# A change to a kernel

A Trainium2 kernel in raw Bass. Each change is traced through the code before it is run; then its result is given, and at the end why.

## The inputs

From the reference program:

~~~python
D_MODEL = 1024
BATCH = 1
SEQ = 1024
DEPTH = 2
DEC_BATCH = 8
DEC_SEQ = 16
PAST_LEN = 1024
CHUNK = 64
Q_BLOCK = 128
N_A = DEPTH // 2
N_B = DEPTH - N_A
A_HEADS = D_MODEL // 128
A_HEAD_DIM = 64
A_V_DIM = 2 * A_HEAD_DIM
A_QK = A_HEADS * 2 * A_HEAD_DIM
A_V = A_HEADS * A_V_DIM
B_HEADS = D_MODEL // 64
B_HEAD_DIM = 64
B_QK = B_HEADS * B_HEAD_DIM
D_FF = 4 * D_MODEL
ROPE_THETA = 10000.0
EPS = 1e-6
NEG = -1e30
kernel_name = 'yoco_diffattn_fox_stream_step'
_drawn_inputs = setup_inputs
def setup_inputs(seed: int = 0) -> dict:
    key = jax.random.key(seed)
    ks = jax.random.split(key, 32)
    f32 = jnp.float32
    D = D_MODEL
    def nrm(k, shape, scale):
        return jax.random.normal(k, shape, f32) * scale
    x_prompt = nrm(ks[0], (BATCH, SEQ, D), 1.0)
    x_sample = nrm(ks[1], (DEC_BATCH, DEC_SEQ, D), 1.0)
    cache_a_k = nrm(ks[2], (N_A, DEC_BATCH, PAST_LEN, 2 * A_HEADS, A_HEAD_DIM), 1.0)
    cache_a_v = nrm(ks[3], (N_A, DEC_BATCH, PAST_LEN, A_HEADS, A_V_DIM), 1.0)
    cache_b_k = nrm(ks[4], (DEC_BATCH, PAST_LEN, B_HEADS, B_HEAD_DIM), 1.0)
    cache_b_v = nrm(ks[5], (DEC_BATCH, PAST_LEN, B_HEADS, B_HEAD_DIM), 1.0)
    cache_b_logf = jax.nn.log_sigmoid(
        jax.random.uniform(ks[6], (DEC_BATCH, PAST_LEN, B_HEADS), f32, 1.0, 5.0)
        + nrm(ks[7], (DEC_BATCH, PAST_LEN, B_HEADS), 1.0))
    norm_attn = 1.0 + nrm(ks[8], (DEPTH, D), 0.02)
    norm_mlp = 1.0 + nrm(ks[9], (DEPTH, D), 0.02)
    w_qkv_a = nrm(ks[10], (N_A, D, 2 * A_QK + A_V), D ** -0.5)
    lambda_q1 = nrm(ks[11], (N_A, A_HEAD_DIM), 0.1)
    lambda_k1 = nrm(ks[12], (N_A, A_HEAD_DIM), 0.1)
    lambda_q2 = nrm(ks[13], (N_A, A_HEAD_DIM), 0.1)
    lambda_k2 = nrm(ks[14], (N_A, A_HEAD_DIM), 0.1)
    subln_a = 1.0 + nrm(ks[15], (N_A, A_V_DIM), 0.02)
    w_o_a = nrm(ks[16], (N_A, A_V, D), A_V ** -0.5)
    norm_kv = 1.0 + nrm(ks[17], (D,), 0.02)
    w_kvf = nrm(ks[18], (D, 2 * B_QK + B_HEADS), D ** -0.5)
    b_f = jax.random.uniform(ks[19], (B_HEADS,), f32, 1.0, 5.0)
    w_q_b = nrm(ks[20], (N_B, D, B_QK), D ** -0.5)
    w_o_b = nrm(ks[21], (N_B, B_QK, D), B_QK ** -0.5)
    w_up = nrm(ks[22], (DEPTH, D, D_FF), D ** -0.5)
    w_down = nrm(ks[23], (DEPTH, D_FF, D), D_FF ** -0.5)
    norm_final = 1.0 + nrm(ks[24], (D,), 0.02)
    return {'x_prompt': x_prompt, 'x_sample': x_sample,
            'cache_a_k': cache_a_k, 'cache_a_v': cache_a_v,
            'cache_b_k': cache_b_k, 'cache_b_v': cache_b_v, 'cache_b_logf': cache_b_logf,
            'norm_attn': norm_attn, 'norm_mlp': norm_mlp, 'w_qkv_a': w_qkv_a,
            'lambda_q1': lambda_q1, 'lambda_k1': lambda_k1, 'lambda_q2': lambda_q2, 'lambda_k2': lambda_k2,
            'subln_a': subln_a, 'w_o_a': w_o_a, 'norm_kv': norm_kv, 'w_kvf': w_kvf, 'b_f': b_f,
            'w_q_b': w_q_b, 'w_o_b': w_o_b, 'w_up': w_up, 'w_down': w_down, 'norm_final': norm_final}
def setup_inputs(seed=0):
    import zlib
    import numpy as np
    out = dict(_drawn_inputs(seed))
    spreads = {}
    factors = {'subln_a': 3.915,
     'norm_kv': 22.489,
     'norm_final': 23.312,
     'norm_mlp': 4.727,
     'cache_b_k': 8.0,
     'cache_b_v': 8.0,
     'cache_b_logf': 8.0}
    for name, (base, spread) in spreads.items():
        noise = np.random.default_rng([zlib.crc32(name.encode()), seed]).standard_normal(out[name].shape)
        drawn = base * np.exp(spread * noise) if base else spread * noise
        out[name] = __import__('jax').numpy.asarray(drawn.astype(out[name].dtype))
    for name, factor in factors.items():
        out[name] = (out[name] * factor).astype(out[name].dtype)
    return out
~~~

## The kernel

This version passes the check below. Parts that the changes do not touch are left out, as marked.

~~~python
from contextlib import ExitStack
import numpy as np
import concourse.bass as bass
from concourse import mybir
F32 = mybir.dt.float32
F32R = mybir.dt.float32r
ALU = mybir.AluOpType
ACT = mybir.ActivationFunctionType
AX = mybir.AxisListType.X
P = 128
D = 1024
KT = D // P
SEQ = 1024
RT = SEQ // P + 1
ROWS = RT * P
NB, NQ = 8, 16
PAST = 1024
CT = PAST // P
NKEY = PAST + P
# ... lines 20 to 23 left out
QS = 64.0 ** -0.5
# ... lines 25 to 35 left out
NHSEL = 16 * 128 + 2 * 128
# ... lines 37 to 71 left out
class Core:
    def __init__(self, nc, ctx, hsel):
        self.nc, self.hsel, self.sems = nc, hsel, []
# ... lines 75 to 93 left out
    def sb(name, shape, dt=F32):
        return ctx.enter_context(nc.sbuf_tensor(f"{tag}_{name}", shape, dt))
# ... lines 96 to 102 left out
def start_phase(nc, core, x_prompt, x_sample, table, lams):
    with ExitStack() as ctx:
        sb, ps, sem = scope(core, ctx, "st")
# ... lines 106 to 109 left out
        s_load, s_dot, s_exp, s_v = sem("load"), sem("dot"), sem("exp"), sem("v")
# ... lines 111 to 120 left out
        def _(act):
            act.wait_ge(s_dot, 2)
            act.activation(ex[:], dots[:], ACT.Exp).then_inc(s_exp, 1)
        @block.vector
        def _(dve):
            dve.wait_ge(s_load, 16 * (5 + RT))
            for i in range(2):
                if i:
                    dve.wait_ge(s_dot, 1)
                dve.tensor_tensor_reduce(prod[:], lv[:, 2 * i, :], lv[:, 2 * i + 1, :], 1.0, 0.0,
                                         ALU.mult, ALU.add, dots[:, i:i + 1]).then_inc(s_dot, 1)
            dve.wait_ge(s_exp, 1)
            dve.tensor_tensor(core.neglam[:], ex[:, 1:2], ex[:, 0:1], ALU.subtract).then_inc(s_v, 1)
# ... lines 134 to 136 left out
            dve.tensor_scalar(core.lamcol[:], core.const[:, C_LAM + 1:C_LAM + 2], core.neglam[:, 0:1], -1.0,
                              ALU.mult, ALU.mult).then_inc(s_v, 1)
# ... lines 139 to 141 left out
class Norm:
    def __init__(self, core, sb, ps, sem, tag, kind, gain, src=None, buffers=2):
        self.core, self.kind, self.gain_src, self.src = core, kind, gain, src
# ... lines 145 to 174 left out
    def scalar(self, act, r):
# ... lines 176 to 181 left out
        if self.own_rows:
            self.buffer_free(act, r)
            act.activation(self.buffer(r), self.core.h[:, r, :], ACT.Square,
                           accum_out=self.stat[:, r, 0:1]).then_inc(self.s_sq, 1)
# ... lines 186 to 197 left out
    def high(self, act, r):
        if self.kind == "final":
            return
        for g in range(2):
            act.wait_ge(self.s_tp, 2 * r + g + 1)
            act.activation(self.core.xt_hi[:, 4 * g:4 * g + 4, r * P:(r + 1) * P], self.bank[g][:],
                           ACT.Copy).then_inc(self.s_hi, 1)
    def vector(self, dve, r):
# ... lines 206 to 228 left out
        if self.own_rows:
            dve.scalar_tensor_tensor(x, self.core.h[:, r, :], self.rstd[:, r, 0:1], self.gain[:], ALU.mult,
                                     ALU.mult).then_inc(self.s_xn, 1)
        else:
            own(dve.tensor_tensor(xh, xh, self.rstd[:, r, :].unsqueeze(2).to_broadcast([P, 8, P]), ALU.mult))
            dve.tensor_tensor(xh, xh, self.gain[:].unsqueeze(1).to_broadcast([P, 8, P]),
                              ALU.mult).then_inc(self.s_xn, 1)
    def low(self, dve, r):
        if self.kind == "final":
            return
        for g in range(2):
            dve.wait_ge(self.s_hi, 2 * r + g + 1)
            hi = self.core.xt_hi[:, 4 * g:4 * g + 4, r * P:(r + 1) * P]
            dve.tensor_tensor(self.core.xt_lo[:, 4 * g:4 * g + 4, r * P:(r + 1) * P], self.bank[g][:],
                              hi.bitcast(F32), ALU.subtract).then_inc(self.s_lo, 1)
# ... lines 244 to 264 left out
def dense_phase(nc, core, tag, kind, gain, src, pieces, forget=None, following=None):
    with ExitStack() as ctx:
        sb, ps, sem = scope(core, ctx, tag)
# ... lines 268 to 289 left out
        s_st = [sem("store0"), sem("store1")]
# ... lines 291 to 334 left out
        def _(pool):
            if forget:
# ... lines 337 to 339 left out
                pool.tensor_tensor(flo[:], fraw[:], fhi[:].bitcast(F32), ALU.subtract).then_inc(s_fw, 1)
            for n in range(PARTS * len(pieces)):
                k, slot = n % PARTS * KP, n // PARTS % 2
                pool.wait_ge(s_whi, n + 1)
                pool.tensor_tensor(wlo[:, slot, k:k + KP, :], raw[:, n % 2], whi[:, slot, k:k + KP, :].bitcast(F32),
                                   ALU.subtract).then_inc(s_wlo, 1)
# ... lines 346 to 383 left out
        def _(dve):
            rotations = [0]
            def forget_values():
# ... lines 387 to 390 left out
                dve.tensor_scalar(u[:], z[:], -1.0, None, ALU.mult).then_inc(s_fv, 1)
# ... lines 392 to 402 left out
                dve.tensor_tensor(t[:], t[:], e[:], ALU.mult).then_inc(s_fv, 1)
                dve.reciprocal(m[:], u[:]).then_inc(s_fv, 1)
                dve.wait_ge(s_fv, 10)
                dve.tensor_tensor(t[:], t[:], m[:], ALU.mult).then_inc(s_fv, 1)
                dve.tensor_scalar(z[:], z[:], 0.0, None, ALU.min).then_inc(s_fv, 1)
                dve.wait_ge(s_fv, 12)
                dve.tensor_tensor(z[:], z[:], t[:], ALU.subtract).then_inc(s_fv, 1)
            def out_rows(n, r, do, dst):
# ... lines 411 to 416 left out
                if n >= 2:
                    dve.wait_ge(s_st[n % 2], 16 * (n // 2))
# ... lines 419 to 428 left out
                dve.tensor_tensor(tcv, v, cos, ALU.mult).then_inc(s_rot, 1)
                dve.tensor_tensor(tsv, v, sin, ALU.mult).then_inc(s_rot, 1)
# ... lines 431 to 433 left out
                dve.tensor_tensor(ov[:, :, 0, :], tcv[:, :, 0, :], tsv[:, :, 1, :], ALU.subtract).then_inc(s_rot, 1)
# ... lines 435 to 451 left out
        def _(act):
            def weight_highs(piece):
                if piece >= 2:
                    act.wait_ge(s_mm, RT * (piece - 1))
                for n in range(PARTS * piece, PARTS * (piece + 1)):
                    k = n % PARTS * KP
                    act.wait_ge(s_raw[n % 2], 16 * (n // 2 + 1))
                    act.activation(whi[:, piece % 2, k:k + KP, :], raw[:, n % 2], ACT.Copy).then_inc(s_whi, 1)
            def forget_values():
                act.wait_ge(s_fv, 3)
                act.activation(e[:], t[:], ACT.Exp).then_inc(s_fa, 1)
# ... lines 463 to 468 left out
            for i, group in enumerate(passes):
                def body(r):
# ... lines 471 to 473 left out
                    if stores:
                        prompt, sample, d0 = pieces[i][3]
                        act.wait_ge(s_ev, n + 1)
                        act.dma_start(rows_of(prompt, sample, r)[:, d0:d0 + HALF],
                                      ob[:, n % 2, :]).then_inc(s_st[n % 2], 16)
# ... lines 479 to 491 left out
            if stores:
                for k in range(2):
                    act.wait_ge(s_st[k], 16 * ((NT - k + 1) // 2))
            if forget:
                act.wait_ge(s_fo, 32)
def mlp_phase(nc, core, tag, w_up, w_down, following, y_rows=None):
    with ExitStack() as ctx:
        sb, ps, sem = scope(core, ctx, tag)
# ... lines 500 to 515 left out
        def _(sp):
            nxt.sync(sp)
            with sp.Fori(0, STEPS) as i:
                sp.wait_ge(s_ul, i + 1)
                sp.dma_start(up_raw[:], w_up[:, bass.ts(i, FC)].rearrange("(k p) n -> p k n", p=P)).then_inc(s_ur, 16)
                sp.wait_ge(s_dl, i + 1)
                sp.dma_start(dn_raw[:], w_down[bass.ts(i, FC), :].rearrange("(k p) n -> p k n", p=P)).then_inc(s_dr, 16)
# ... lines 523 to 525 left out
        def _(pool):
            pool.sem_inc(s_ul, 1)
            pool.sem_inc(s_dl, 1)
            with pool.Fori(0, STEPS) as i:
                pool.wait_ge(s_uh, i + 1)
                pool.tensor_tensor(up_lo[:], up_raw[:], up_hi[:].bitcast(F32), ALU.subtract).then_inc(s_ul, 1)
                pool.wait_ge(s_dh, i + 1)
                pool.tensor_tensor(dn_lo[:], dn_raw[:], dn_hi[:].bitcast(F32), ALU.subtract).then_inc(s_dl, 1)
# ... lines 534 to 570 left out
        def _(act):
            act.sem_inc(s_sq, 2)
            def up_high(i):
                act.wait_ge(s_ur, i * 16 + 16)
                act.wait_ge(s_um, i * NU + 1)
                act.activation(up_hi[:], up_raw[:], ACT.Copy).then_inc(s_uh, 1)
            def step(i):
                act.wait_ge(s_dr, i * 16 + 16)
                act.wait_ge(s_dm, i * ND + 1)
                act.activation(dn_hi[:], dn_raw[:], ACT.Copy).then_inc(s_dh, 1)
                for n in range(NU):
# ... lines 582 to 586 left out
                    act.activation(hid_hi[:, f, g * GW:(g + 1) * GW], sq[:, n % 2, :], ACT.Copy).then_inc(s_hh, 1)
# ... lines 588 to 597 left out
        def _(dve):
            def step(i, last=False):
                def square(n):
                    dve.wait_ge(s_ue, i * NU + n + 1)
                    dve.tensor_tensor(sq[:, n % 2, :], rl[:, n % 2, :], rl[:, n % 2, :], ALU.mult).then_inc(s_sq, 1)
                def low(n):
# ... lines 604 to 606 left out
                    dve.tensor_tensor(hid_lo[:, f, g * GW:(g + 1) * GW], sq[:, n % 2, :], hi,
                                      ALU.subtract).then_inc(s_hl, 1)
# ... lines 609 to 623 left out
def prompt_attention(nc, core, tag, fox, q_rows, k_rows, v_rows, logf, cum, o_rows):
    with ExitStack() as ctx:
        sb, ps, sem = scope(core, ctx, tag)
        QT, PAIRS, TURNS = SEQ // P, 8, 4
# ... lines 628 to 632 left out
        pr = sb("probs", [P, 2, 2, SEQ])
        wT = sb("wT", [P, 2, NM, SEQ])
        ost = sb("o_rows", [P, 2, QT, P])
        nmx, dsum, rinv, fac = (sb(n, [P, 2 * QT]) for n in ("neg_max", "row_sum", "inv_sum", "factor"))
# ... lines 637 to 643 left out
        s_kd, s_qd, s_t, s_kh, s_s, s_nm, s_e, s_f, s_w, s_pv, s_oe, s_of, s_c = (
            sem(x) for x in ("kd", "qd", "t", "kh", "s", "nm", "exp", "fac", "w", "pv", "oe", "of", "c"))
        s_vd, s_te, s_od = ([sem(f"{n}{b}") for b in range(2)] for n in ("vd", "te", "od"))
        if fox:
# ... lines 648 to 650 left out
            s_lf, s_cv, s_cd, s_qb = sem("lf"), sem("cv"), sem("cd"), sem("qb")
# ... lines 652 to 679 left out
        def _(sp):
            def load_k(p):
                v = k_rows[0:SEQ, bass.ts(p, P)].rearrange("(t p) e -> p t e", p=P)
                for m in range(2):
                    for dup in range(2):
                        sp.dma_start(kd[:, :, m, dup, :], v[:, :, m * 64:m * 64 + 64]).then_inc(s_kd, 16)
# ... lines 686 to 690 left out
            def load_v(p, par):
                sp.dma_start(vr[:, par], v_rows[0:SEQ, bass.ts(p, P)].rearrange(
                    "(t p) e -> p t e", p=P)).then_inc(s_vd[par], 16)
# ... lines 694 to 697 left out
            if fox:
                sp.dma_start(lf[:], logf.rearrange("(r p) h -> p r h", p=P)).then_inc(s_lf, 16)
# ... lines 700 to 703 left out
            if fox:
                sp.wait_ge(s_cv, 11)
                sp.dma_start(cum[:], cp[:].bitcast(F32)).then_inc(s_cd, 16)
                sp.wait_ge(s_cd, 16)
# ... lines 708 to 726 left out
        def _(pool):
# ... lines 728 to 730 left out
            def store(it, par):
                pool.wait_ge(s_oe, it * (2 * QT) + (QT * (par + 1) + 1))
                pool.dma_start(o_rows[0:SEQ, bass.ts(it * 2 + par, P)].rearrange("(t p) e -> p t e", p=P),
# ... lines 734 to 742 left out
        def _(pe):
            for s, n in ((s_te[0], 1), (s_te[1], 1), (s_ke, 1), (s_e, 2), (s_oe, 1), (s_of, 2)):
                pe.sem_inc(s, n)
            if fox:
                pe.wait_ge(s_lf, 16)
                for t in range(QT):
                    ins = pe.transpose(S[0][0:16, t // 4, (t % 4) * P:(t % 4 + 1) * P], lf[:, t, :], core.ident)
                ins.then_inc(s_cv, 1)
# ... lines 751 to 760 left out
            def scores(turn, s, m):
# ... lines 762 to 769 left out
                pe.wait_ge(s_e, it * 32 + (2 * s + m + 1))
# ... lines 771 to 782 left out
            def weights(turn, s, m):
                n0, it = turn.w[s, m], turn.it
                if fox:
                    pe.wait_ge(s_e, it * 32 + (2 * s + m + 3))
                else:
                    pe.wait_ge(s_w, it * (2 * QT) + (s + 1))
                for x, (k0, cnt) in enumerate(groups[s]):
                    b = (n0 + x) % 2
                    pe.wait_ge(s_te[b], turn.fills(n0 + x) + 1)
                    for y in range(cnt):
                        ins = pe.transpose(T[b][:, y * P:(y + 1) * P], pr[:, s % 2, m, (k0 + y) * P:(k0 + y + 1) * P],
                                           core.ident)
                    ins.then_inc(s_t, 1)
            def values(turn, s, m):
                t, par, it = tiles[s], s // QT, turn.it
                if m == 0:
                    pe.wait_ge(s_oe, it * (2 * QT) + (s + 1))
                if s % QT == 0 and m == 0:
                    pe.wait_ge(s_vd[par], it * 16 + 16)
                n0 = turn.w[s, m]
                out = O[:, 64 * m:64 * m + 64] if fox else O[:]
                for x, (k0, cnt) in enumerate(groups[s]):
                    pe.wait_ge(s_te[(n0 + x) % 2], turn.fills(n0 + x) + 2)
                    for k in range(k0, k0 + cnt):
                        v = vr[:, par, k, 64 * m:64 * m + 64] if fox else vr[:, par, k, :]
                        ins = pe.matmul(out, wT[:, s % 2, m, k * P:(k + 1) * P], v, start=k == 0, stop=k == t)
                ins.then_inc(s_pv, 1)
            def run(turn):
                for s in range(2 * QT):
                    for m in range(2):
# ... lines 813 to 816 left out
                        if fox or m:
                            if s:
                                values(turn, s - 1, m if fox else 0)
                            weights(turn, s, m if fox else 0)
                for m in range(NM):
                    values(turn, 2 * QT - 1, m)
# ... lines 823 to 825 left out
            if fox:
                pe.wait_ge(s_cv, 11)
# ... lines 828 to 834 left out
        def kq_high(eng, j, done, par, bank=K):
            keys, m, t0 = kq_parts(j)
            eng.wait_ge(s_kt, done + 1)
            if fox and not keys:
                eng.activation(q2b[0:64, par, m, t0 * P:t0 * P + HALF], bank[0:64, :], ACT.Copy,
                               scale=QS).then_inc(s_qb, 1)
            eng.activation((khi if keys else q2)[:, par, m, t0 * P:t0 * P + HALF], bank[:], ACT.Copy,
                           scale=1.0 if keys else QS).then_inc(s_kh, 1)
        def kq_low(eng, j, done, par, bank=K):
# ... lines 844 to 846 left out
            if keys:
                rows = slice(0, 64) if fox else slice(0, P)
                ins = eng.tensor_tensor(klo[rows, par, m, cols], bank[rows, :], khi[rows, par, m, cols].bitcast(F32),
                                        ALU.subtract)
            else:
                q = q2[64:P, par, m, cols]
                ins = eng.scalar_tensor_tensor(q, bank[64:P, :], QS, q.bitcast(F32), ALU.mult, ALU.subtract)
            ins.then_inc(s_ke, 1)
        def weights_out(eng, copy, turn, s, m, mine):
            for x, (k0, cnt) in enumerate(groups[s]):
                n = turn.w[s, m] + x
                if mine(n):
                    eng.wait_ge(s_t, turn.units(n) + 1)
                    copy(wT[:, s % 2, m, k0 * P:(k0 + cnt) * P], T[n % 2][:, 0:cnt * P]).then_inc(s_te[n % 2], 1)
        @block.scalar
        def _(act):
            def exp(turn, s, m):
                n, col = (tiles[s % (2 * QT)] + 1) * P, 2 * (s % QT) + m
                act.wait_ge(s_nm, turn.it * 32 + (2 * s + m + 1))
                act.activation(pr[:, s % 2, m, 0:n], S[m][:].rearrange("p a b -> p (a b)")[:, 0:n], ACT.Exp,
                               bias=nmx[:, col:col + 1], accum_out=dsum[:, col:col + 1]).then_inc(s_e, 1)
            def copy(o, x):
                return act.activation(o, x, ACT.Copy)
            def run(turn):
                for s in range(2 * QT):
                    for m in range(2):
                        for j in turn.kq_of(s, m):
                            kq_high(act, j, turn.it * 16 + (8 + j), (j // 8 + 1) % 2)
                        if turn.has_next(s):
                            exp(turn, s + 1, m)
                        if fox or m:
                            weights_out(act, copy, turn, s, m if fox else 0, lambda n: not fox or n % 2 == 0)
            for j in range(8):
                kq_high(act, j, j, 0, FIRST[j % 2])
            exp(Turn(0), 0, 0)
            exp(Turn(0), 0, 1)
# ... lines 883 to 886 left out
        def _(dve):
            if fox:
                k_one, q_one = (core.const[64:P, C_AUX + x:C_AUX + x + 1].to_broadcast([64, 4 * SEQ]) for x in range(2))
                dve.tensor_copy(klo[64:P].rearrange("p a b c -> p (a b c)"), k_one).then_inc(s_c, 1)
                dve.tensor_copy(q2b[64:P].rearrange("p a b c -> p (a b c)"), q_one).then_inc(s_c, 1)
            def cumulate():
                zero = pr[0:16, 0, 0, :]
                dve.memset(zero, 0.0).then_inc(s_cv, 1)
                dve.wait_ge(s_cv, 2)
                dve.tensor_copy(c[:], S[0][0:16, :, :].rearrange("p a b -> p (a b)")).then_inc(s_cv, 1)
                dve.wait_ge(s_cv, 3)
                dve.tensor_tensor_scan(c[:], c[:], zero, 0.0, ALU.add, ALU.add).then_inc(s_cv, 1)
                dve.wait_ge(s_cv, 4)
                dve.tensor_copy(cp[:, 2, :], c[:]).then_inc(s_cv, 1)
                dve.wait_ge(s_cv, 5)
                dve.tensor_tensor(cp[:, 3, :], c[:], cp[:, 2, :].bitcast(F32), ALU.subtract).then_inc(s_cv, 1)
                dve.wait_ge(s_cv, 6)
                dve.tensor_scalar(cp[:, 0, :], cp[:, 2, :].bitcast(F32), -1.0, None, ALU.mult).then_inc(s_cv, 1)
                dve.tensor_scalar(cp[:, 1, :], cp[:, 3, :].bitcast(F32), -1.0, None, ALU.mult).then_inc(s_cv, 1)
                dve.wait_ge(s_cv, 8)
                dve.wait_ge(s_c, 4)
                dve.memset(zero, 0.0).then_inc(s_cv, 3)
            def maximum(turn, s, m):
                n, col = (tiles[s % (2 * QT)] + 1) * P, 2 * (s % QT) + m
                dve.wait_ge(s_s, turn.it * 32 + (2 * s + m + 1))
                dve.tensor_reduce(nmx[:, col:col + 1], S[m][:].rearrange("p a b -> p (a b)")[:, 0:n],
                                  AX, ALU.max, negate=True).then_inc(s_nm, 1)
            def combine(turn, s):
                d = s % QT
                dve.wait_ge(s_e, turn.it * 32 + (2 * s + 4))
# ... lines 917 to 921 left out
                dve.tensor_scalar(fac[:, d:d + 1], dsum[:, 2 * d:2 * d + 1], rinv[:, 2 * d + 1:2 * d + 2],
                                  core.neglam[:, 0:1], ALU.mult, ALU.mult).then_inc(s_f, 1)
                dve.wait_ge(s_f, turn.it * (4 * QT) + (2 * s + 2))
                dve.scalar_tensor_tensor(pr[:, s % 2, 0, 0:n], pr[:, s % 2, 1, 0:n], fac[:, d:d + 1],
                                         pr[:, s % 2, 0, 0:n], ALU.mult, ALU.add).then_inc(s_w, 1)
            def outputs(turn, s):
                t, d, par, it = tiles[s], s % QT, s // QT, turn.it
                dve.wait_ge(s_pv, it * (2 * QT * NM) + (s + 1) * NM)
                if d == 0:
                    dve.wait_ge(s_of, it * 2 + (par + 1))
                if fox:
                    dve.wait_ge(s_f, it * (2 * QT) + (s + 1))
                    dve.tensor_tensor(ost[:, par, t, :].rearrange("p (s e) -> p s e", s=2),
                                      O[:].rearrange("p (s e) -> p s e", s=2),
                                      rinv[:, 2 * d:2 * d + 2].unsqueeze(2).to_broadcast([P, 2, 64]),
                                      ALU.mult).then_inc(s_oe, 1)
                else:
                    dve.tensor_scalar(ost[:, par, t, :], O[:], rinv[:, 2 * d:2 * d + 1], None,
                                      ALU.mult).then_inc(s_oe, 1)
            def run(turn):
                for s in range(2 * QT):
                    for m in range(2):
                        if turn.has_next(s):
                            maximum(turn, s + 1, m)
# ... lines 946 to 951 left out
                    if s:
                        outputs(turn, s - 1)
                outputs(turn, 2 * QT - 1)
# ... lines 955 to 958 left out
            maximum(Turn(0), 0, 0)
            maximum(Turn(0), 0, 1)
# ... lines 961 to 963 left out
def decode_attention(nc, core, tag, fox, q_rows, k_new, v_new, k_cache, v_cache, logf_new, logf_cache, cum, o_rows):
    with ExitStack() as ctx:
        sb, ps, sem = scope(core, ctx, tag)
        KR = VR = 4
        kr, vr = sb("k_tiles", [P, KR, D]), sb("v_tiles", [P, VR, D])
        nr, vn = sb("new_rows", [P, 2, D]), sb("v_new", [P, D])
        nT = sb("new_T", [P, 2, KT, P])
        qbd = sb("q_diag", [P, KT, 32])
        kT = sb("kT", [P, 2, KT, P])
        sc = sb("scores", [P, 2, NKEY])
        pr = sb("probs", [P, 2, NKEY])
# ... lines 975 to 981 stand in the diff
        OB = [ps(f"ob{x}", [P, P]) for x in range(2)]
        s_new, s_nt, s_ne, s_qb, s_ktr, s_qk, s_sm, s_mx, s_nm, s_e, s_cf, s_ptr, s_pv, s_oe, s_sel, s_st = (
            sem(x) for x in ("new", "nt", "ne", "qb", "ktr", "qk", "sm", "mx", "nm", "exp", "cf", "ptr", "pv", "oe",
                             "sel", "st"))
        s_kd, s_vd = [sem(f"kd{x}") for x in range(KR)], [sem(f"vd{x}") for x in range(VR)]
        s_ke, s_se, s_pe = ([sem(f"{n}{x}") for x in range(2)] for n in ("ke", "se", "pe"))
        s_oo = sem("oo")
        if fox:
            lf = sb("logf", [P, CT, P])
            lfn, lbd = sb("logf_new", [P, 16]), sb("logf_diag", [P, P])
# ... lines 992 to 1017 stand in the diff
                    .then_inc(s_kd[t % KR], 16)
            def load_v(b, t):
                sp.wait_ge(s_pv, b * (CT + 1) + (t + 2 if t >= VR else t + 1))
                sp.dma_start(vr[:, t % VR, :], v_cache[bass.ds(b * CT + t, 1)].rearrange("a p n -> (a p) n"))\
                    .then_inc(s_vd[t % VR], 16)
# ... lines 1023 to 1031 stand in the diff
        @block.gpsimd
        def _(pool):
            pool.memset(qbd[:], 0.0).then_inc(s_qb, 1)
            pool.wait_ge(s_qb, 1)
            pool.wait_ge(s_ne, 4)
            with pool.Fori(0, NB) as b:
                pool.wait_ge(s_sm, b + 1)
                for m in range(2):
                    rows = slice(64 * m, 64 * m + 64)
                    pool.tensor_copy(qbd[rows, :, 16 * m:16 * m + 16], nT[rows, 0, :, bass.ts(b, NQ)]).then_inc(s_qb, 1)
        @block.tensor
        def _(pe):
            for s, n in ((s_ktr, 2 * KR), (s_qk, 2), (s_pv, VR + 1), (s_sm, 1), (s_e, 1),
                         (s_sel, 1), (s_ptr, 1), (s_cf, 1), (s_ke[0], 1), (s_ke[1], 1), (s_se[0], 1),
                         (s_se[1], 1), (s_pe[0], 1), (s_pe[1], 1), (s_oe, 1), (s_oo, 1)):
                pe.sem_inc(s, n)
            pe.wait_ge(s_new, 32)
            for x in range(2):
                for g in range(2):
                    if x:
                        pe.wait_ge(s_ne, g + 1)
                    for c_ in range(4):
# ... lines 1054 to 1060 stand in the diff
                ins.then_inc(s_ct, 1)
# ... lines 1062 to 1069 stand in the diff
                for g in range(2):
                    pe.wait_ge(s_ke[g], b * CT + t + 1)
                    for c_ in range(4):
                        ins = pe.transpose(KB[g][:, c_, :], kr[:, t % KR, (4 * g + c_) * P:(4 * g + c_ + 1) * P],
                                           core.ident)
                    ins.then_inc(s_ktr, 1)
            def scores(b, t):
                pair = t // 2
                bank, use = pair % 2, pair // 2
                if t % 2 == 0:
                    pe.wait_ge(s_se[bank], b * SU[bank] + use + 1)
                if t == 0:
                    pe.wait_ge(s_qb, b * 2 + 3)
                if t < CT:
                    for g in range(2):
                        pe.wait_ge(s_ke[g], b * CT + t + 2)
                for g in range(2):
                    out = SB[bank][:, t % 2, g, :]
                    for j in range(4):
                        k = kT[:, t % 2, 4 * g + j, :] if t < CT else nT[:, 1, 4 * g + j, :]
                        ins = pe.matmul(out[32 * j:32 * j + 32, :], qbd[:, 4 * g + j, :], k,
                                        start=True, stop=not fox and t < CT, skip_group_check=True)
                    if t == CT:
# ... lines 1093 to 1099 stand in the diff
                bank, use = pair % 2, pair // 2
                pe.wait_ge(s_pe[bank], b * PU[bank] + use + 1)
                if pair == 0:
                    pe.wait_ge(s_e, b * 2 + 3)
                for t in range(2 * pair, min(2 * pair + 2, CT + 1)):
                    for g in range(2):
                        ins = pe.transpose(PB[bank][:, t % 2, g, :], pr[:, g, t * P:(t + 1) * P], core.ident)
                ins.then_inc(s_ptr, 1)
            def values(b, t):
                pair = t // 2
                if t == 0:
                    pe.wait_ge(s_oe, b + 1)
                    pe.wait_ge(s_st, 16)
                if t % 2 == 0:
                    pe.wait_ge(s_pe[pair % 2], b * PU[pair % 2] + pair // 2 + 2)
                if t < CT:
                    pe.wait_ge(s_vd[t % VR], b * 32 + 16 * (t // VR + 1))
                for g in range(2):
                    for j in range(4):
                        cols = slice((4 * g + j) * P, (4 * g + j + 1) * P)
                        v = vr[:, t % VR, cols] if t < CT else vn[:, cols]
                        ins = pe.matmul(OB[g][32 * j:32 * j + 32, :], pT[:, t, g, 32 * j:32 * j + 32], v,
                                        start=t == 0, stop=t == CT)
                ins.then_inc(s_pv, 1)
# ... lines 1124 to 1134 left out
                                                start=True, stop=True)
                        else:
                            c0 = C_SELA + j * 16
                            ins = pe.matmul(out[0:16, j * P:(j + 1) * P], core.const[:, c0:c0 + 16], obd[:, g, :],
                                            start=True, stop=True)
                    ins.then_inc(s_sel, 1)
# ... lines 1141 to 1163 stand in the diff
                eng.wait_ge(s_ktr, b * 16 + (2 * t + half + 1 + 2 * KR))
                eng.wait_ge(s_qk, b * CT + t + 1)
                copy(kT[:, t % 2, 4 * half:4 * half + 4, :], KB[half][:]).then_inc(s_ke[half], 1)
            def scores(b, pair):
                if pair % 2 != half:
                    return
                n = 2 if pair < CT // 2 else 1
                if n == 2:
                    eng.wait_ge(s_qk, b * CT + 2 * pair + 2 + 2)
                else:
                    eng.wait_ge(s_sm, b + 2)
                if pair < 2:
                    eng.wait_ge(s_e, b * 2 + 1)
                dst = sc[:, :, 2 * pair * P:(2 * pair + n) * P].rearrange("p g (t k) -> p t g k", t=n)
                for x in range(n):
                    ins = copy(dst[:, x], SB[half][:, x])
                ins.then_inc(s_se[half], 1)
            def probs(b, pair):
                if pair % 2 != other:
                    return
                n = 2 if pair < CT // 2 else 1
                eng.wait_ge(s_ptr, b * 5 + pair + 2)
                if pair < 2:
                    eng.wait_ge(s_pv, b * (CT + 1) + VR + 1)
                copy(pT[:, 2 * pair:2 * pair + n], PB[other][:, 0:n]).then_inc(s_pe[other], 1)
            def selected(b):
                eng.wait_ge(s_sel, b * 2 + other + 2)
# ... lines 1191 to 1211 stand in the diff
        def _(act):
            def copy(o, x):
                return act.activation(o, x, ACT.Copy)
            def outputs(b):
                act.wait_ge(s_pv, b * (CT + 1) + (CT + 2 + VR))
                act.wait_ge(s_cf, b * 2 + 3)
                act.wait_ge(s_sel, b * 2 + 1)
# ... lines 1219 to 1255 stand in the diff
                                  ALU.mult).then_inc(s_cv, 1)
                dve.wait_ge(s_ct, 1)
                for x in range(2):
                    dve.wait_ge(s_cv, 2 + x)
                    src = SB[x][:].rearrange("p a b c -> p (a b c)")
                    dve.tensor_tensor_scan(ca[:, x * HALF:(x + 1) * HALF], src, zero[:, 0:HALF],
                                           ca[:, HALF - 1:HALF] if x else 0.0, ALU.add, ALU.add).then_inc(s_cv, 1)
                dve.wait_ge(s_ct, 2)
# ... lines 1264 to 1286 stand in the diff
                dve.reciprocal(coef[:], ds[:]).then_inc(s_cf, 2 if fox else 1)
                if not fox:
# ... lines 1289 to 1302 stand in the diff
    yp = o["y_prompt"].rearrange("a s d -> (a s) d")
    ys = o["y_sample"].rearrange("b s d -> (b s) d")
    kv = {}
    for n in ("ak_p", "av_p", "ak_s", "av_s"):
        kv[n] = o[n].rearrange("n b s h e -> (n b s) (h e)")
    for n in ("bk_p", "bv_p", "bk_s", "bv_s"):
        kv[n] = o[n].rearrange("b s h e -> (b s) (h e)")
    fp, fs = (o[n].rearrange("b s h -> (b s) h") for n in ("bf_p", "bf_s"))
    cak = a["cache_a_k"].rearrange("n b (t p) h e -> (n b t) p (h e)", p=P)
    cav = a["cache_a_v"].rearrange("n b (t p) h e -> (n b t) p (h e)", p=P)
    cbk = a["cache_b_k"].rearrange("b (t p) h e -> (b t) p (h e)", p=P)
# ... lines 1314 to 1320 stand in the diff
        core = Core(nc, ctx, a["head_sel"])
        start_phase(nc, core, xp, xs, a["const"],
                    [a[n] for n in ("lambda_q1", "lambda_k1", "lambda_q2", "lambda_k2")])
        wa = a["w_qkv_a"].rearrange("n d e -> (n d) e")
        with ExitStack() as rows:
            core.normed_rows(rows, "a")
# ... lines 1327 to 1357 left out
        decode_attention(nc, core, "db", True, q[SEQ:ROWS, :], kv["bk_s"], kv["bv_s"], cbk, cbv, fs,
                         a["cache_b_logf"], cum, ao)
# ... lines 1360 to 1372 left out
_OUTS = {"y_prompt": (1, SEQ, D), "y_sample": (NB, NQ, D), "ak_p": (1, 1, SEQ, 16, 64), "av_p": (1, 1, SEQ, 8, 128),
         "bk_p": (1, SEQ, 16, 64), "bv_p": (1, SEQ, 16, 64), "bf_p": (1, SEQ, 16),
         "ak_s": (1, NB, NQ, 16, 64), "av_s": (1, NB, NQ, 8, 128),
         "bk_s": (NB, NQ, 16, 64), "bv_s": (NB, NQ, 16, 64), "bf_s": (NB, NQ, 16)}
def kernel(**inputs):
# ... lines 1378 to 1382 left out
    table, head_sel = constant_tables()
    arrays, a, o = {}, {}, {}
    for name, x in [(n, inputs[n]) for n in _INS] + [("const", table), ("head_sel", head_sel)]:
        x = _np.ascontiguousarray(x)
        arrays[f"in_{name}"] = x
        a[name] = nc.dram_tensor(f"in_{name}", x.shape, _mybir.dt.from_np(x.dtype), kind="ExternalInput").ap()
    for name, shape in _OUTS.items():
        o[name] = nc.dram_tensor(f"out_{name}", shape, F32, kind="ExternalOutput").ap()
# ... lines 1391 to 1393 left out
~~~

## The check

Each version is built for the chip and then run in the instruction-level simulator with its race detector on. The run must end, and the outputs must be finite and agree with the reference within bounds. A version can fail by a data race, a semaphore race, a deadlock, NaN or inf, wrong values, a read of memory that it has not written, or a refusal by the build. The simulator fills memory that was never written with NaN and refuses most reads of bytes that still belong to an earlier tile.

## Change 1, to the kernel above

~~~diff
--- before.py
+++ after.py
@@ -975,7 +975,8 @@
         pT = sb("probs_T", [P, CT + 1, 2, P])
         obd = sb("o_diag", [P, 2, P])
         oo = sb("o_out", [16, D])
-        mx, nmx, ds, coef = sb("max", [P, 2]), sb("neg_max", [P, 2]), sb("sum", [P, 2]), sb("coef", [P, 2])
+        mx = sb("max", [P, 2, 5])
+        nmx, ds, coef = sb("neg_max", [P, 2]), sb("sum", [P, 2]), sb("coef", [P, 2])
         KB = [ps(f"kb{x}", [P, 4, P]) for x in range(2)]
         SB = [ps(f"sb{x}", [P, 2, 2, P]) for x in range(2)]
         PB = [ps(f"pb{x}", [P, 2, 2, P]) for x in range(2)]
@@ -992,26 +993,33 @@
             ca = sb("cum", [P, NKEY])
             zero = sb("zeros", [P, PAST])
             cn = sb("cum_new", [P, NQ])
-            cb = sb("key_bias", [16, NB, NKEY])
-            hs = sb("head_rows", [16, 2, P])
+            ch = sb("bias_parts", [P, 2, NKEY], F32R)
+            cb = sb("key_bias", [32, NB, NKEY], F32R)
+            hs, hsr = sb("head_rows", [32, 2, P]), sb("head_sel", [32, 2, P], F32R)
             s_lf, s_ct, s_cv, s_cd = sem("lf"), sem("ct"), sem("cv"), sem("cd")
         block = ctx.enter_context(nc.Block())
         W0 = C_WIN[1] if fox else C_WIN[0]
         SU, PU = (3, 2), (4, 3)
+        VALUES = [[], [], [], [0], [1, 2], [3, 4], [5, 6], [7, 8], []]
+        PROBS = [[], [], [0], [1], [2], [3], [4], [], []]
         @block.sync
         def _(sp):
             sp.dma_start(nr[:, 0, :], q_rows).then_inc(s_new, 16)
             sp.dma_start(nr[:, 1, :], k_new).then_inc(s_new, 16)
             if fox:
                 sp.dma_start(lfn[:], logf_new).then_inc(s_lf, 16)
-                sp.dma_start(hs[:].rearrange("a g p -> a (g p)"), core.hsel[:, 2048:NHSEL]).then_inc(s_lf, 16)
+                for x in range(2):
+                    sp.dma_start(hs[16 * x:16 * x + 16].rearrange("a g p -> a (g p)"),
+                                 core.hsel[:, 2048:NHSEL]).then_inc(s_lf, 16)
                 for b in range(NB):
                     sp.dma_start(lf[:, :, b * 16:(b + 1) * 16],
                                  logf_cache[b].rearrange("(t p) h -> p t h", p=P)).then_inc(s_lf, 16)
-                sp.wait_ge(s_cv, 8)
-                sp.dma_start(cum, ca[:]).then_inc(s_cd, 16)
+                sp.wait_ge(s_cv, 11)
+                sp.dma_start(cum.rearrange("a p k -> p a k"), ch[:].bitcast(F32)).then_inc(s_cd, 16)
                 sp.wait_ge(s_cd, 16)
-                sp.dma_start(cb[:], cum.rearrange("(b h) k -> h b k", h=16)).then_inc(s_cd, 16)
+                for x in range(2):
+                    sp.dma_start(cb[16 * x:16 * x + 16].bitcast(F32),
+                                 cum[x].rearrange("(b h) k -> h b k", h=16)).then_inc(s_cd, 16)
             def load_k(b, t):
                 sp.wait_ge(s_ktr, b * 16 + 2 * t + 2)
                 sp.dma_start(kr[:, t % KR, :], k_cache[bass.ds(b * CT + t, 1)].rearrange("a p n -> (a p) n"))\
@@ -1023,9 +1031,11 @@
             for t in range(CT):
                 load_k(0, t)
             with sp.Fori(1, NB) as b:
-                for t in range(CT):
-                    load_k(b, t)
-                    load_v(b - 1, t)
+                for t in range(CT + 2):
+                    if t < CT:
+                        load_k(b, t)
+                    if t >= 2:
+                        load_v(b - 1, t - 2)
             for t in range(CT):
                 load_v(NB - 1, t)
             sp.wait_ge(s_st, 16 * NB + 16)
@@ -1054,7 +1064,7 @@
                         ins = pe.transpose(KB[g][:, c_, :], nr[:, x, (4 * g + c_) * P:(4 * g + c_ + 1) * P], core.ident)
                     ins.then_inc(s_nt, 1)
             if fox:
-                pe.wait_ge(s_lf, 160)
+                pe.wait_ge(s_lf, 176)
                 for t in range(CT):
                     ins = pe.transpose(SB[t // 4][:].rearrange("p a b c -> p (a b c)")[:, (t % 4) * P:(t % 4 + 1) * P],
                                        lf[:, t, :], core.ident)
@@ -1062,8 +1072,8 @@
                 pe.wait_ge(s_cv, 2)
                 pe.matmul(OB[0][:, 0:NQ], lbd[:], core.const[:, C_FRAME:C_FRAME + NQ],
                           start=True, stop=True).then_inc(s_ct, 1)
-                pe.wait_ge(s_cd, 32)
-                pe.wait_ge(s_cv, 8)
+                pe.wait_ge(s_cd, 48)
+                pe.wait_ge(s_cv, 11)
             pe.wait_ge(s_ne, 4)
             def keys(b, t):
                 pe.wait_ge(s_kd[t % KR], b * 32 + 16 * (t // KR + 1))
@@ -1093,7 +1103,7 @@
                         ins = pe.matmul(out, core.ident, core.const[:, bass.ds(b * -16 + (W0 + 112), P)],
                                         start=False, stop=not fox, skip_group_check=True)
                     if fox:
-                        ins = pe.matmul(out, hs[:, g, :], cb[:, bass.ds(b, 1), t * P:(t + 1) * P].rearrange(
+                        ins = pe.matmul(out, hsr[:, g, :], cb[:, bass.ds(b, 1), t * P:(t + 1) * P].rearrange(
                             "h a k -> h (a k)"), start=False, stop=True, skip_group_check=True)
                 ins.then_inc(s_qk if t < CT else s_sm, 1)
             def probs(b, pair):
@@ -1141,23 +1151,27 @@
             def stream(bs, bv):
                 if bs is not None:
                     keys(bs, 0)
-                if bv is not None:
-                    probs(bv, 0)
                 for t in range(CT + 1):
                     if bs is not None:
                         if t + 1 < CT:
                             keys(bs, t + 1)
                         scores(bs, t)
                     if bv is not None:
-                        if t % 2 == 1:
-                            probs(bv, t // 2 + 1)
-                        values(bv, t)
+                        for v in VALUES[t]:
+                            values(bv, v)
+                        for pair in PROBS[t]:
+                            probs(bv, pair)
                 if bv is not None:
                     select(bv)
             stream(0, None)
             with pe.Fori(1, NB) as b:
                 stream(b, b - 1)
             stream(None, NB - 1)
+        def partial_maximum(b, pair):
+            x, use, n = pair % 2, pair // 2, 2 if pair < CT // 2 else 1
+            nc.vector.wait_ge(s_se[x], b * SU[x] + use + 2)
+            nc.vector.tensor_reduce(mx[:, :, pair:pair + 1], sc[:, :, 2 * pair * P:(2 * pair + n) * P], AX,
+                                    ALU.max).then_inc(s_mx, 1)
         def evacuation(eng, copy, half):
             other = 1 - half
             def keys(b, t):
@@ -1191,21 +1205,27 @@
                 eng.wait_ge(s_st, b * 16 + 16)
                 copy(oo[:, other * HALF:(other + 1) * HALF],
                      PB[other][:].rearrange("p a b c -> p (a b c)")[0:16, :]).then_inc(s_pe[other], 1)
-            def stream(bs, bv, outputs):
+            def stream(bs, bv, softmax, outputs=None, maximum=None):
                 if bs is not None:
                     keys(bs, 0)
-                if bv is not None:
-                    probs(bv, 0)
                 for t in range(CT + 1):
+                    if bv is not None and t in softmax:
+                        softmax[t](bv)
                     if bs is not None:
                         if t + 1 < CT:
                             keys(bs, t + 1)
                         if t % 2 == 1 or t == CT:
                             scores(bs, t // 2)
-                    if bv is not None and t % 2 == 1:
-                        probs(bv, t // 2 + 1)
+                            if half:
+                                partial_maximum(bs, t // 2)
+                    if bv is not None:
+                        for pair in PROBS[t]:
+                            probs(bv, pair)
+                if bs is not None and maximum:
+                    maximum(bs)
                 if bv is not None:
-                    outputs(bv)
+                    if outputs:
+                        outputs(bv)
                     selected(bv)
             return stream
         @block.scalar
@@ -1219,37 +1239,35 @@
                 for g in range(2):
                     ins = act.activation(obd[:, g, :], OB[g][:], ACT.Copy, scale=coef[:, g:g + 1])
                 ins.then_inc(s_oe, 1)
-            def exps(b):
-                for g in range(2):
-                    act.wait_ge(s_nm, b * 2 + g + 1)
+            def exp(b, g):
+                if g == 0:
+                    act.wait_ge(s_nm, b + 1)
                     act.wait_ge(s_ptr, b * 5 + 1)
                     act.wait_ge(s_cf, b * 2 + 1)
-                    act.activation(pr[:, g, :], sc[:, g, :], ACT.Exp, bias=nmx[:, g:g + 1], scale=QS,
-                                   accum_out=ds[:, g:g + 1]).then_inc(s_e, 1)
-            act.dma_start(vn[:], v_new).then_inc(s_st, 16)
+                act.activation(pr[:, g, :], sc[:, g, :], ACT.Exp, bias=nmx[:, g:g + 1],
+                               accum_out=ds[:, g:g + 1]).then_inc(s_e, 1)
             for x in range(2):
-                act.wait_ge(s_nt, 2 * x + 1)
-                copy(nT[:, x, 0:4, :], KB[0][:]).then_inc(s_ne, 1)
-                act.wait_ge(s_nt, 2 * x + 2)
-                copy(nT[:, x, 4:8, :], KB[1][:]).then_inc(s_ne, 1)
+                for g in range(2):
+                    act.wait_ge(s_nt, 2 * x + g + 1)
+                    act.activation(nT[:, x, 4 * g:4 * g + 4, :], KB[g][:], ACT.Copy,
+                                   scale=1.0 if x else QS).then_inc(s_ne, 1)
             stream = evacuation(act, copy, 0)
             def store(b):
                 for g in range(2):
                     act.wait_ge(s_pe[g], b * PU[g] + PU[g] + 1)
                 act.dma_start(o_rows[bass.ds(b * NQ + SEQ, NQ), :], oo[:]).then_inc(s_st, 16)
-            stream(0, None, outputs)
-            exps(0)
+            softmax = {0: lambda b: exp(b, 0), 1: lambda b: exp(b, 1)}
+            stream(0, None, softmax, outputs)
             with act.Fori(1, NB) as b:
-                stream(b, b - 1, outputs)
+                stream(b, b - 1, softmax, outputs)
                 store(b - 1)
-                exps(b)
-            stream(None, NB - 1, outputs)
+            stream(None, NB - 1, softmax, outputs)
             store(NB - 1)
         @block.vector
         def _(dve):
             if fox:
                 dve.memset(zero[:], 0.0).then_inc(s_cv, 1)
-                dve.wait_ge(s_lf, 160)
+                dve.wait_ge(s_lf, 176)
                 dve.tensor_tensor(lbd[:].rearrange("p (b h) -> p b h", h=16),
                                   lfn[:].unsqueeze(1).to_broadcast([P, NB, 16]),
                                   core.const[:, C_STREAM:C_STREAM + NB].unsqueeze(2).to_broadcast([P, NB, 16]),
@@ -1264,23 +1282,23 @@
                 dve.wait_ge(s_cv, 4)
                 dve.tensor_tensor_scan(cn[:], OB[0][:, 0:NQ], zero[:, 0:NQ], 0.0, ALU.add, ALU.add).then_inc(s_cv, 1)
                 dve.wait_ge(s_cv, 5)
-                dve.tensor_copy(mx[:, 0:1], ca[:, PAST - 1:PAST]).then_inc(s_cv, 1)
+                dve.tensor_copy(coef[:, 0:1], ca[:, PAST - 1:PAST]).then_inc(s_cv, 1)
                 dve.wait_ge(s_cv, 6)
-                dve.tensor_scalar(ca[:, 0:PAST], ca[:, 0:PAST], mx[:, 0:1], -1.0 / QS, ALU.subtract,
+                dve.tensor_scalar(ca[:, 0:PAST], ca[:, 0:PAST], coef[:, 0:1], -1.0, ALU.subtract,
                                   ALU.mult).then_inc(s_cv, 1)
                 dve.wait_ge(s_cv, 7)
                 dve.scalar_tensor_tensor(ca[:, PAST:NKEY].rearrange("p (b q) -> p b q", q=NQ),
-                                         cn[:].unsqueeze(1).to_broadcast([P, NB, NQ]), -1.0 / QS,
+                                         cn[:].unsqueeze(1).to_broadcast([P, NB, NQ]), -1.0,
                                          core.const[:, C_STREAM:C_STREAM + NB].unsqueeze(2).to_broadcast([P, NB, NQ]),
                                          ALU.mult, ALU.mult).then_inc(s_cv, 1)
-            def maxima(b):
-                for x in range(2):
-                    dve.wait_ge(s_se[x], b * SU[x] + SU[x] + 1)
-                for g in range(2):
-                    dve.tensor_reduce(mx[:, g:g + 1], sc[:, g, :], AX, ALU.max).then_inc(s_mx, 1)
-                for g in range(2):
-                    dve.wait_ge(s_mx, b * 2 + g + 1)
-                    dve.tensor_scalar(nmx[:, g:g + 1], mx[:, g:g + 1], -QS, None, ALU.mult).then_inc(s_nm, 1)
+                dve.wait_ge(s_cv, 8)
+                dve.tensor_copy(ch[:, 0, :], ca[:]).then_inc(s_cv, 1)
+                dve.wait_ge(s_cv, 9)
+                dve.tensor_tensor(ch[:, 1, :], ca[:], ch[:, 0, :].bitcast(F32), ALU.subtract).then_inc(s_cv, 1)
+                dve.tensor_copy(hsr[:], hs[:]).then_inc(s_cv, 1)
+            def maximum(b):
+                dve.wait_ge(s_mx, b * 5 + 5)
+                dve.tensor_reduce(nmx[:], mx[:], AX, ALU.max, negate=True).then_inc(s_nm, 1)
             def coefficients(b):
                 dve.wait_ge(s_e, b * 2 + 3)
                 dve.wait_ge(s_oe, b + 1)
@@ -1289,14 +1307,10 @@
                     dve.wait_ge(s_cf, b * 2 + 2)
                     dve.tensor_scalar(coef[:], coef[:], core.lamcol[:, 0:1], None, ALU.mult).then_inc(s_cf, 1)
             stream = evacuation(dve, dve.tensor_copy, 1)
-            stream(0, None, lambda b: None)
-            maxima(0)
-            coefficients(0)
+            stream(0, None, {2: coefficients}, None, maximum)
             with dve.Fori(1, NB) as b:
-                stream(b, b - 1, lambda b: None)
-                maxima(b)
-                coefficients(b)
-            stream(None, NB - 1, lambda b: None)
+                stream(b, b - 1, {2: coefficients}, None, maximum)
+            stream(None, NB - 1, {2: coefficients}, None)
 def stream_step(nc, a, o, stop=99):
     xp = a["x_prompt"].rearrange("a s d -> (a s) d")
     xs = a["x_sample"].rearrange("b s d -> (b s) d")
@@ -1314,7 +1328,7 @@
     cbv = a["cache_b_v"].rearrange("b (t p) h e -> (b t) p (h e)", p=P)
     q = nc.dram_tensor("q_scratch", [ROWS, D], F32).ap()
     ao = nc.dram_tensor("o_scratch", [ROWS, D], F32).ap()
-    cum = nc.dram_tensor("cum_scratch", [P, NKEY], F32).ap()
+    cum = nc.dram_tensor("cum_scratch", [2, P, NKEY], F32).ap()
     cum_parts = nc.dram_tensor("cum_parts_scratch", [16, 4, SEQ], F32).ap()
     qd = (q[0:SEQ, :], q[SEQ:ROWS, :])
     with ExitStack() as ctx:
~~~

### Trace

1. The diff, hunk by hunk.
- `mx` grows from [P,2] to [P,2,5].
- New `ch` [P,2,NKEY] F32R, `hsr` [32,2,P] F32R; `cb` and `hs` go to 32 partitions, `cb` becomes F32R. New tables `VALUES`, `PROBS`.
- Sync: `hs` loaded twice (`s_lf` gains 16); `ch` stored to `cum` after `s_cv` 11; `cb` loaded in two DMAs on `s_cd`.
- Sync loop: `load_v` lags `load_k` by two tiles.
- PE: waits `s_lf` 176, `s_cd` 48, `s_cv` 11; the bias matmul takes `hsr`.
- PE `stream`: `values` and `probs` follow the tables; new `partial_maximum` on DVE (`s_se`, `s_mx`).
- Evacuation `stream`: softmax hooks inside the t loop, `maximum` after it.
- ACT: `exps` becomes `exp(b, g)` without `scale=QS`; QS moves to the q copy into `nT`; the line `act.dma_start(vn[:], v_new).then_inc(s_st, 16)` is removed.
- DVE: `coef[:, 0:1]` as scratch, hi/lo split into `ch`, `hsr` copy, `maximum`, `coefficients` as the t=2 hook.
- `cum` becomes [2,P,NKEY].

2. Setup counts, fox path. `s_lf`: `lfn` 16, two `hs` 32, eight `lf` 128, total 176, equal to both new waits. `s_cv`: 8 after the `scalar_tensor_tensor`, 9 after the `ch[:, 0, :]` copy, 11 after the subtract and the `hsr` copy. The waits at 11 need the full count. `s_cd`: 16 for the store, waited alone, then 32 more gives 48. These totals agree.

3. Removed block: the `vn` load. Who writes `vn` now? The tensor is declared in `nr, vn = sb("new_rows", ...), sb("v_new", [P, D])` and read in `values`: `v = vr[...] if t < CT else vn[:, cols]`. The sync block begins with loads of `nr[:, 0, :]` and `nr[:, 1, :]` only. Lines 964 to 1123 and 1135 to 1299 of `decode_attention` are printed in the listing or the diff. Lines 1124 to 1134 lie in the PE block's `select`. No added line names `vn` or `v_new`. So `vn` has no writer left.

4. The increment that goes with that block. Producers of `s_st` before the change: the `vn` load (16) and `store(b)`: `act.dma_start(o_rows[...], oo[:]).then_inc(s_st, 16)`, once per batch. Total 16 + 16·8 = 144, which matches the unchanged `sp.wait_ge(s_st, 16 * NB + 16)` = 144. The PE seed list holds `s_ktr, s_qk, s_pv, s_sm, s_e, s_sel, s_ptr, s_cf, s_ke, s_se, s_pe, s_oe, s_oo`; `s_st` is absent. After the change `s_st` starts at 0 and only the stores raise it, to at most 128.

5. Waits on `s_st`, all unchanged:
- PE `values`, t == 0: `pe.wait_ge(s_st, 16)`.
- `selected(b)` on ACT and DVE: `eng.wait_ge(s_st, b * 16 + 16)`.
- Sync, at the end: 144.

6. PE run by hand, first call of `decode_attention`. `stream(0, None)` does `keys(0, ·)` and `scores(0, ·)` and touches no `s_st`. In `Fori` b=1, bv=0: t=0,1 have empty lists; t=2 issues `probs(0, 0)`, which waits `s_e` ≥ 3. ACT's hooks at t=0 and t=1 raise `s_e` from the seed 1 to 3, so that wait can be met. At t=3, `VALUES[3] = [0]` calls `values(0, 0)`: `s_oe` ≥ 1 is met by the seed, then `s_st` ≥ 16 finds 0. PE holds here until a store completes.

7. Can the first store run without PE? ACT's trip b=1 is `stream(1, 0, softmax, outputs)` followed by `store(0)`. ACT cannot leave the t loop: `keys(1, 5)` at t=4 waits `s_ktr` ≥ 16 + (10 + 0 + 1 + 8) = 35. PE has issued `keys(1, 0..4)` before blocking, so `s_ktr` = 8 + 16 + 10 = 34. Beyond that, `outputs(0)` waits `s_pv` ≥ 9·0 + 8 + 2 + 4 = 14, that is the seed 5 plus nine `values` calls, none of which has run. And `selected(0)` itself waits `s_st` ≥ 16 ahead of `store(0)` on the same queue. The cycle is closed twice over: PE waits on the store, and the store stands behind waits on PE and on its own increment. No schedule breaks it.

8. Does the unwritten `vn` get read first? Its first read is `values(0, 8)` at t=7, later in PE's program than the blocking wait in `values(0, 0)`. The read is never issued, so the fault of step 3 stays latent.

9. Accesses before the block, `partial_maximum(0, pair)`. It waits `s_se[x]` ≥ b·SU[x] + use + 2. Seed 1; ACT copies pairs 0, 2, 4 giving 2, 3, 4; DVE copies pairs 1, 3 giving 2, 3. Pair 4: x=0, use=2, wait 4, n=1, columns 1024:1152 = NKEY. Each reduce follows the copy it reads. `maximum(0)` waits `s_mx` ≥ 5, after all five columns of `mx` are written.

10. `exp(0, 0)` waits `s_nm` ≥ 1, raised by `maximum(0)`; `exp(0, 1)` is behind it on ACT, and `nmx` was written whole by one instruction. Could `scores(1, ·)` overwrite `sc` under the exps? Both evacuators wait `s_e` ≥ 1·2 + 1 = 3 for pair < 2. Could `partial_maximum(1, 0)` overwrite `mx` while `maximum(0)` reads it? It waits `s_se[0]` ≥ 5, raised by ACT's copy issued after `exp(0, 0)`, which waited on `s_nm`. That chain orders the two.

11. `coefficients(0)` at DVE t=2 waits `s_e` ≥ 3 and `s_oe` ≥ 1, then reads `ds`, written by both exps. Ordered by `s_e`.

12. Sync. `load_v(0, t)` waits `s_pv` ≥ t+1 for t < 4, met by the seed 5; t=4 needs 6, which never comes. `load_k(1, 5)` needs `s_ktr` ≥ 28 and is reached. Sync stalls too, as a consequence of step 7.

13. Build. Added SBUF is `ch` at 2·1152·4 = 9216 B and `hsr` at 1024 B per partition, fox only; the total cannot be formed since `Core`'s allocations are left out. The Trainium skill's page "DMA: Bandwidth & Descriptors" states that a float32r destination always casts and needs GpSimd; the sync DMAs use `cb[...].bitcast(F32)` and `ch[:].bitcast(F32)`, so no cast is asked. The bias matmul has `hsr` and `cb` both F32R on partitions 0 to 31, with N = 128. The DVE subtract has both inputs starting at partition 0. Whether a DMA-written F32R operand is accepted, the Trainium skill does not say.

14. Scaling. q is scaled by QS once in `nT[:, 0]`, the exp and the maximum drop QS, and the bias drops 1/QS: consistent. The mask constant is no longer scaled by QS; its value is in lines left out.

15. Weighing. Two faults follow from the one removed DMA: the lost 16 on `s_st` and the unwritten `vn`. The first blocks PE at `values(0, 0)` on every schedule, before the second can be met. The accesses traced ahead of that point are ordered. A build refusal over space or F32R remains a smaller possibility. The forecast is a deadlock in the first decode attention.

Verdict before the run: it deadlocks (chance of passing: 2 in 100).

### Result

The version deadlocked.

~~~text
DeadlockException: Deadlock detected!
simulate(): machine quiescent with 5 timeline(s) still parked — deadlock:
  Core 0: PE waits for ACT, ACT waits for PE.
  The program has branches, so an instruction said to be still to come may never run.
  Core 0: PE is stuck at I-5286 (RegisterAlu, just before kernel.py:1131): da_st (Sem160) is 0 and must be >= 16. ACT I-5836 (DMACopy, kernel.py:1258) would add 16, but comes 28 instructions after I-17484, where ACT is stuck; 1 more instruction would add to it.
  Core 0: ACT is stuck at I-17484 (FusedRegOps, just before kernel.py:1234): da_ptr (Sem156) is 2 and must be >= 3. PE I-5257 (Matmult, kernel.py:1116) adds 1 on each pass of its loop, and PE is stuck in that loop at I-5286; 9 more instructions would add to it.
  Core 0: SP is stuck at I-17462 (FusedRegOps, just before kernel.py:1029): da_pv (Sem157) is 5 and must be >= 6. PE I-5300 (Matmult, kernel.py:1131) would add 1, but comes 9 instructions after I-5286, where PE is stuck; 17 more instructions would add to it.
  Core 0: PL is stuck at I-17468 (FusedRegOps, just before kernel.py:1051): da_sm (Sem151) is 2 and must be >= 3. PE I-5515 (Matmult, kernel.py:1103) would add 1, but comes 173 instructions after I-5286, where PE is stuck.
  Core 0: DVE is stuck at I-5996 (EventSemaphore, just before kernel.py:1180): da_ktr (Sem149) is 34 and must be >= 36. PE I-5154 (Matmult, kernel.py:1083) adds 1 on each pass of its loop, and PE is stuck in that loop at I-5286; 15 more instructions would add to it.
~~~

## Trying a fix

Steps 3 to 6 found it: PE's `da_st` is 0 against 16. ACT's `da_ptr` 2 against 3 is `probs(0, 1)`, behind PE's `values(0, 0)` and earlier than step 7's stop. Restoring the `vn` load supplies both data and count; seeding `s_st` would leave `vn` unwritten.

~~~diff
--- before.py
+++ after.py
@@ -1247,4 +1247,5 @@
                 act.activation(pr[:, g, :], sc[:, g, :], ACT.Exp, bias=nmx[:, g:g + 1],
                                accum_out=ds[:, g:g + 1]).then_inc(s_e, 1)
+            act.dma_start(vn[:], v_new).then_inc(s_st, 16)
             for x in range(2):
                 for g in range(2):
~~~

The load raises `s_st` to 16 without waiting on PE, so `values(0, 0)` can start, and with eight stores the total is 144, as the last sync wait needs. No tile is added. `values` waits for this load before any read of `vn`. The remaining risk is a fault in the new order of `values` and `probs`, or in the float32r bias parts, that the deadlock hid; the printed counts show none, so passing is likely. Chance of passing: 93 in 100.

The patched version passed the check.

The pass confirms that the lost `vn` load was the whole failure the check could find, and that the softmax hooks, the `VALUES` and `PROBS` order and the float32r bias parts run behind it; no hunk was tested alone, and the patched version was not run on a chip. The patch cures the fault, since it restores both the data and the 16. It gives up nothing the change set out to do.

## Why change 1 failed

The rule comes from the code: the count that a wait asks for must be reachable by increments that are not themselves behind that wait. The wait for 16 in `values` and the one in `selected` also stand in the kernel before the change, where the `vn` load gave `s_st` its first 16 independently of PE. Without it the first increment left is that of `store(0)`, which sits behind both.

A chip would hang as well; the Trainium skill's page "Debugging Trainium Hangs" names unsatisfiable semaphore waits as a cause.

The trace in hindsight. Steps 4 to 6 decided it. Step 7 is right that ACT cannot leave the t loop, but ACT never reaches the wait it named: "`keys(1, 5)` at t=4 waits `s_ktr` ≥ … 35". ACT stops one t earlier, in `probs(0, 1)` at t=3. Step 7's count of 34 for `s_ktr` and step 12's 5 against 6 for `s_pv` hold. Step 3 assumed that the left-out lines of `select` write no `vn`, and step 14 left the mask value to left-out lines; the patched version passes with step 14's scaling. Step 13's "fox only" count of added SBUF missed `mx`, which grows from 8 B to 40 B per partition on both paths. Its build doubts are settled by the first run, which was built and simulated. The unwritten `vn` was never read in a run.

To carry over. When a change removes or moves a DMA, list every wait on the semaphore it incremented and recount whether each value waited for can still be reached by increments that do not sit behind that wait; check also who now writes its destination.
